# A change to a kernel

A Trainium2 kernel in Tile for eight cores. Each change is traced through the code before it is run; then its result is given, and at the end why.

## The reference

~~~python
import math
import jax, jax.numpy as jnp
from jax import lax
import numpy as np
D_MODEL = 1024
BATCH = 1
SEQ = 512
DEPTH = 2
CONV_WIDTH = 512
CONV_KSIZE = 3
ATTN_HEADS = 8
HEAD_DIM = 64
ATTN_WIDTH = ATTN_HEADS * HEAD_DIM
IDX_HEADS = 8
IDX_DIM = 64
INDEX_TOPK = 256
Q_BLOCK = 128
ROPE_THETA = 10000.0
POOL_WINDOWS = (2, 4, 8, 16)
POOL_GROUPS = 4
POOL_WIDTH = 512
POOL_GROUP_DIM = POOL_WIDTH // POOL_GROUPS
N_BRANCHES = 3
RMS_EPS = 1e-6
IN_SPLITS = (CONV_WIDTH, CONV_WIDTH, CONV_WIDTH, CONV_WIDTH,
             ATTN_WIDTH, ATTN_WIDTH, ATTN_WIDTH, ATTN_WIDTH,
             IDX_HEADS * IDX_DIM, IDX_DIM, IDX_HEADS,
             POOL_WIDTH, POOL_WIDTH,
             N_BRANCHES * D_MODEL)
IN_WIDTH = 4 * CONV_WIDTH + 4 * ATTN_WIDTH + IDX_HEADS * IDX_DIM + IDX_DIM + IDX_HEADS + 2 * POOL_WIDTH + N_BRANCHES * D_MODEL
kernel_name = "hybrid_gated_conv_dsa_pool_trunk"
def rms_norm(x, g):
    xf = x.astype(jnp.float32)
    y = xf * lax.rsqrt(jnp.mean(xf * xf, axis=-1, keepdims=True) + RMS_EPS)
    return (y * g.astype(jnp.float32)).astype(x.dtype)
def split_columns(p):
    out = []
    off = 0
    for n in IN_SPLITS:
        out.append(p[..., off:off + n])
        off += n
    return out
def rope_tables(seq_len, dim):
    inv = 1.0 / (ROPE_THETA ** (jnp.arange(0, dim, 2, dtype=jnp.float32) / dim))
    ang = jnp.arange(seq_len, dtype=jnp.float32)[:, None] * inv[None, :]
    return jnp.cos(ang), jnp.sin(ang)
def apply_rope(x, cos, sin):
    xf = x.astype(jnp.float32)
    half = xf.shape[-1] // 2
    x1, x2 = xf[..., :half], xf[..., half:]
    c, s = cos[None, :, None, :], sin[None, :, None, :]
    return jnp.concatenate([x1 * c - x2 * s, x2 * c + x1 * s], axis=-1).astype(x.dtype)
def short_conv_mixer(b, c, xin, gate, conv_w, w_out):
    S = xin.shape[1]
    z = c * xin
    zp = jnp.pad(z, ((0, 0), (CONV_KSIZE - 1, 0), (0, 0)))
    y = conv_w[0] * zp[:, 0:S]
    for j in range(1, CONV_KSIZE):
        y = y + conv_w[j] * zp[:, j:j + S]
    y = b * y * jax.nn.silu(gate)
    return y @ w_out
def sparse_attention_mixer(q, k, v, gate, iq, ik, iw, q_g, k_g, cos, sin, w_out):
    B, S, _ = q.shape
    q = apply_rope(rms_norm(q.reshape(B, S, ATTN_HEADS, HEAD_DIM), q_g), cos, sin)
    k = apply_rope(rms_norm(k.reshape(B, S, ATTN_HEADS, HEAD_DIM), k_g), cos, sin)
    v = v.reshape(B, S, ATTN_HEADS, HEAD_DIM)
    iq = apply_rope(iq.reshape(B, S, IDX_HEADS, IDX_DIM), cos, sin)
    ik = apply_rope(ik[:, :, None, :], cos, sin)[:, :, 0, :]
    top_k = min(INDEX_TOPK, S // 4)
    nb = S // Q_BLOCK
    def to_blocks(a):
        return jnp.swapaxes(a.reshape((B, nb, Q_BLOCK) + a.shape[2:]), 0, 1)
    starts = jnp.arange(nb, dtype=jnp.int32) * Q_BLOCK
    key_pos = jnp.arange(S, dtype=jnp.int32)
    def block_fn(args):
        qb, iqb, iwb, t0 = args
        tq = t0 + jnp.arange(Q_BLOCK, dtype=jnp.int32)
        sc = jnp.einsum('bqhd,bsd->bqhs', iqb, ik).astype(jnp.float32) * (IDX_DIM ** -0.5)
        score = jnp.einsum('bqhs,bqh->bqs', jax.nn.relu(sc), iwb.astype(jnp.float32)) * (IDX_HEADS ** -0.5)
        admissible = key_pos[None, :] <= tq[:, None]
        score = jnp.where(admissible[None], score, -jnp.inf)
        _, idx = lax.top_k(score, top_k)
        valid = idx <= tq[None, :, None]
        k_sel = jax.vmap(lambda kb, ib: kb[ib])(k, idx)
        v_sel = jax.vmap(lambda vb, ib: vb[ib])(v, idx)
        s = jnp.einsum('bqhd,bqkhd->bhqk', qb, k_sel).astype(jnp.float32) * (HEAD_DIM ** -0.5)
        s = jnp.where(valid[:, None], s, -jnp.inf)
        p = jax.nn.softmax(s, axis=-1).astype(v.dtype)
        return jnp.einsum('bhqk,bqkhd->bqhd', p, v_sel)
    o = lax.map(block_fn, (to_blocks(q), to_blocks(iq), to_blocks(iw), starts))
    o = jnp.swapaxes(o, 0, 1).reshape(B, S, ATTN_WIDTH)
    return (o * jax.nn.silu(gate)) @ w_out
def pool_mixer(u, gate, pool_w, pool_scale, w_out):
    B, S, _ = u.shape
    ug = u.reshape(B, S, POOL_GROUPS, POOL_GROUP_DIM)
    cs = jnp.cumsum(ug.astype(jnp.float32), axis=1)
    t = jnp.arange(S)
    means = []
    for gi, w in enumerate(POOL_WINDOWS):
        c = cs[:, :, gi]
        lagged = jnp.pad(c, ((0, 0), (w, 0), (0, 0)))[:, :S]
        cnt = jnp.minimum(t + 1, w).astype(jnp.float32)[None, :, None]
        means.append((c - lagged) / cnt)
    pooled = (jnp.stack(means, axis=2) - ug.astype(jnp.float32)).astype(u.dtype)
    mixed = jnp.einsum('bsgc,gcd->bsgd', pooled, pool_w).reshape(B, S, POOL_WIDTH)
    y = mixed * pool_scale * jax.nn.silu(gate)
    return y @ w_out
def setup_float32(seed: int = 0) -> dict:
    key = jax.random.key(0)
    ks = jax.random.split(key, 13)
    f32 = jnp.float32
    L = DEPTH
    return {
        "x": jax.random.normal(ks[0], (BATCH, SEQ, D_MODEL), f32),
        "norm_g": 1.0 + 0.1 * jax.random.normal(ks[1], (L, D_MODEL), f32),
        "w_in": jax.random.normal(ks[2], (L, D_MODEL, IN_WIDTH), f32) * D_MODEL ** -0.5,
        "conv_w": jax.random.normal(ks[3], (L, CONV_KSIZE, CONV_WIDTH), f32) * CONV_KSIZE ** -0.5,
        "w_out_conv": jax.random.normal(ks[4], (L, CONV_WIDTH, D_MODEL), f32) * CONV_WIDTH ** -0.5,
        "q_norm_g": 1.0 + 0.1 * jax.random.normal(ks[5], (L, HEAD_DIM), f32),
        "k_norm_g": 1.0 + 0.1 * jax.random.normal(ks[6], (L, HEAD_DIM), f32),
        "w_out_attn": jax.random.normal(ks[7], (L, ATTN_WIDTH, D_MODEL), f32) * ATTN_WIDTH ** -0.5,
        "pool_w": jax.random.normal(ks[8], (L, POOL_GROUPS, POOL_GROUP_DIM, POOL_GROUP_DIM), f32) * POOL_GROUP_DIM ** -0.5,
        "pool_scale": 1.0 + 0.1 * jax.random.normal(ks[9], (L, POOL_WIDTH), f32),
        "w_out_pool": jax.random.normal(ks[10], (L, POOL_WIDTH, D_MODEL), f32) * POOL_WIDTH ** -0.5,
        "w_o": jax.random.normal(ks[11], (L, D_MODEL, D_MODEL), f32) * D_MODEL ** -0.5,
    }
def reference_float32(x, norm_g, w_in, conv_w, w_out_conv, q_norm_g, k_norm_g, w_out_attn, pool_w, pool_scale, w_out_pool, w_o):
    B, S, D = x.shape
    cos, sin = rope_tables(S, HEAD_DIM)
    for l in range(DEPTH):
        h = rms_norm(x, norm_g[l])
        p = h @ w_in[l]
        (cb, cc, cx, cgate, q, k, v, agate, iq, ik, iw, pu, pgate, mgate) = split_columns(p)
        y_a = short_conv_mixer(cb, cc, cx, cgate, conv_w[l], w_out_conv[l])
        y_b = sparse_attention_mixer(q, k, v, agate, iq, ik, iw, q_norm_g[l], k_norm_g[l], cos, sin, w_out_attn[l])
        y_c = pool_mixer(pu, pgate, pool_w[l], pool_scale[l], w_out_pool[l])
        g = jax.nn.sigmoid(mgate.reshape(B, S, N_BRANCHES, D))
        merged = g[:, :, 0] * y_a + g[:, :, 1] * y_b + g[:, :, 2] * y_c
        x = x + merged @ w_o[l]
    return x
_drawn_inputs = setup_float32
def setup_float32(seed=0):
    import zlib
    import numpy as np
    out = dict(_drawn_inputs(seed))
    spreads = {}
    factors = {'q_norm_g': 6.33, 'k_norm_g': 7.092}
    for name, (base, spread) in spreads.items():
        noise = np.random.default_rng([zlib.crc32(name.encode()), seed]).standard_normal(out[name].shape)
        drawn = base * np.exp(spread * noise) if base else spread * noise
        out[name] = __import__('jax').numpy.asarray(drawn.astype(out[name].dtype))
    for name, factor in factors.items():
        out[name] = (out[name] * factor).astype(out[name].dtype)
    return out
def setup_inputs():
    return {k: jnp.asarray(v).astype(jnp.bfloat16) for k, v in setup_float32(0).items()}
def reference(**inputs):
    out = reference_float32(**{k: v.astype(jnp.float32) for k, v in inputs.items()})
    return jax.tree.map(lambda v: v.astype(jnp.bfloat16), out)
~~~

## The kernel

This version passes the check below. Parts that the changes do not touch are left out, as marked.

~~~python
from contextlib import nullcontext
import math
import numpy as np
import ml_dtypes
from concourse import mybir
import concourse.bass as bass
from concourse.libnrt import CoreAddress, logical_to_physical_core_id, get_dma_mask_from_physical as mask
A = mybir.AluOpType
F = mybir.ActivationFunctionType
X = mybir.AxisListType
bf = mybir.dt.bfloat16
f16 = mybir.dt.float16
f32 = mybir.dt.float32
f8 = mybir.dt.float16
G = [list(range(8))]
NEG = -1e30
def input_shard_spec():
    return {"x": (None, ("core_a", "core_b", "hbm"), None)}
def _tables():
    inv = 1.0 / (10000.0 ** (np.arange(0, 64, 2, dtype=np.float32) / np.float32(64)))
    ang = np.arange(512, dtype=np.float32)[:, None] * inv[None, :].astype(np.float32)
    c, s = np.cos(ang).T, np.sin(ang).T
    C = np.concatenate([c, c, c, c], 0).astype(np.float32)
    S = np.concatenate([-s, s, -s, s], 0).astype(np.float32)
    t = np.arange(512)
    mask = np.zeros((8, 128, 256), ml_dtypes.bfloat16)
    for r in range(8):
        q = r * 64 + np.arange(64)
        for a in range(2):
            mask[r, 64 * a:64 * a + 64] = np.where(t[None, 256 * a:256 * a + 256] <= q[:, None], 0.0, NEG)
    band = np.zeros((8, 128, 272), np.float16)
    tp = np.arange(128)
    for r in range(8):
        w = (2, 4, 8, 16)[r // 2]
        d = tp[None, :] - tp[:, None]
        inw = (d >= 0) & (d < w)
        cnt = np.minimum(tp + 1, w).astype(np.float64)
        band[r, :, 0:128] = inw / cnt[None, :] - (d == 0)
        band[r, :, 128:256] = inw / float(w) - (d == 0)
        d2 = np.arange(16)[None, :] + 128 - tp[:, None]
        band[r, :, 256:272] = (d2 < w) / float(w)
    tm = lambda z: np.ascontiguousarray(z[:64].T.reshape(4, 128, 64).transpose(1, 0, 2)).astype(np.float32)
    rope = np.ascontiguousarray(np.concatenate([tm(C)[:, :, 0:32], tm(S)], 2))
    core = np.concatenate([C.reshape(128, 8, 64).transpose(1, 0, 2), S.reshape(128, 8, 64).transpose(1, 0, 2)], 2)
    return np.ascontiguousarray(core).astype(np.float32), np.eye(128).astype(ml_dtypes.bfloat16), band, rope, mask
def kernel(tc, ins, outs):
    nc = tc.nc
# ... lines 48 to 56 left out
    with tc.sbuf_pool(name="cst", bufs=1) as K, tc.sbuf_pool(name="wts", bufs=1) as W, \
            tc.sbuf_pool(name="act", bufs=1) as P, tc.sbuf_pool(name="tmp", bufs=1) as T, \
            tc.psum_pool(name="psc", bufs=4) as QS, tc.psum_pool(name="ppj", bufs=4) as QP:
        def ld(shape, src, dt, name, pool=K):
            t = pool.tile(shape, dt, name=name)
            nc.sync.dma_start(out=t[:], in_=src)
            return t
        def exchange(dst, src, stream, behind=None, **pat):
            slots = 22 if not opened else 1
            opened.append(stream)
            with (tc.issue_after(behind.ins) if behind is not None else nullcontext()), tc.collective(replica_groups=G, shared_outs=[dst], sems=slots, stream=f"{stream}{len(opened)}") as cc:
                r = cc.sems[-1]
                inc = cc.remote_dma_broadcast_einops(dst, src, remote_sem=r, **pat)
                trig.append(cc.triggers[-1])
                return cc.wait_inc(r, inc, acquire=[dst])
        mhalf = K.tile([128, 8], f32, name="mhalf")
        nc.vector.memset(mhalf[:], -0.5)
        warmed = T.tile([128, 1], f32, name="warmed")
        nc.scalar.activation(out=warmed[:], in_=mhalf[:, 0:1], func=F.Square)
        hh = P.tile([128, 8, 64], f16, name="hh")
        nc.vector.memset(hh[:], 0.0)
        ones = K.tile([128, 1], f32, name="ones")
        nc.vector.memset(ones[:], 1.0)
        idb = K.tile([128, 128], bf, name="idb")
        nc.scalar.dma_start(out=idb[:], in_=dident[:, :])
        x_own = K.tile([64, 1024], bf, name="x_own", tag="xown")
        nc.sync.dma_start(out=x_own[:], in_=ins["x"][0])
        stg0 = K.tile([16, 128], bf, name="stg0")
        nc.scalar.dma_start(out=stg0[:], in_=ins["norm_g"][:, :].rearrange("l (k p) -> (l k) p", p=128))
        pid_act = nc.scalar.partition_id()
        tb = K.tile([128, 128], f32, name="tb")
        nc.scalar.dma_start(out=tb[:], in_=dcore[bass.ds(pid_act, 1)].rearrange("a p f -> (a p) f"))
        gnr = K.tile([1, 2, 2, 64], bf, name="gnr")
        onesb = K.tile([1, 128], bf, name="onesb")
        nc.vector.memset(onesb[:], 1.0)
        Co, So = tb[:, 0:64], tb[:, 64:128]
        cmt = K.tile([128, 256], bf, name="cmt")
        cmask = cmt[:]
        idt = K.tile([128, 128], f32, name="idt")
        nc.gpsimd.tensor_copy(idt[:], idb[:])
        permt = K.tile([128, 128], f32, name="permt")
        hv2 = lambda z: z.rearrange("p (g h d) -> p g h d", g=2, h=2)
        nc.gpsimd.tensor_copy(hv2(permt[:]), hv2(idt[:])[:, :, ::-1, :])
        selt = K.tile([128, 2, 64], f16, name="selt")
        stg = K.tile([32, 128], bf, name="stg")
        nc.vector.memset(stg[:], 0.0)
        gnb = K.tile([128, 2, 2, 64], bf, name="gnb")
        chain = []
        opened = []
        trig = []
        gate = [None]
        deep = [3]
        def stream(dst, src):
            depth = deep[0]
            d = nc.sync.dma_start(out=dst, in_=src)
            if len(chain) >= depth:
                after(d, chain[-depth])
            if gate[0] is not None:
                after(d, gate[0])
                gate[0] = None
            chain.append(d)
        def after(d, e):
            tc.add_manual_dep(d.ins, e.ins.name, mybir.DependencyInfo(mybir.DependencyClass.Sync, mybir.DependencyReason.DATA), reason="pace")
# ... lines 120 to 122 left out
        def load(l, *names):
            w, wi = wl[l], w_in[l]
            def piece(t, lo, start, n, k0=0, k1=8):
                src = wi[:, k0:k1, start:start + n] if isinstance(start, int) else wi[:, k0:k1, bass.ds(start, n)]
                stream(t[:, k0:k1, lo:lo + n], src)
            for nm in names:
                if nm == "idx":
                    w["ikw"] = W.tile([128, 8, 72], bf, name=f"wikw{l}")
                    w["idx"] = W.tile([128, 8, 512], bf, name=f"widx{l}", tag="widxA" if l == 0 else "widxB")
                    w["ikr"] = W.tile([128, 8, 2, 64], bf, name=f"wikr{l}", tag="wikr")
                    piece(w["ikw"], 0, 4608, 72)
                    for k, k1 in ((0, 2), (2, 4), (4, 6), (6, 8)) if l == 0 else ((0, 2), (2, 4), (4, 8)):
                        piece(w["idx"], 0, 4096, 512, k, k1)
                elif nm in ("kq", "cA", "cB", "ag"):
                    w[nm] = W.tile([128, 8, 128], bf, name=f"w{nm}{l}")
                    for i, c in enumerate({"kq": (2560, 2048), "cA": (512, 0), "cB": (1024, 1536), "ag": (3584, 5192)}[nm]):
                        piece(w[nm], 64 * i, pid * 64 + c, 64)
                elif nm == "uv":
                    w["uv"] = W.tile([128, 8, 192], bf, name=f"wuv{l}")
                    piece(w["uv"], 0, grp * 128 + 4680, 128)
                elif nm == "v":
                    piece(w["uv"], 128, pid * 64 + 3072, 64)
                elif nm == "mg":
                    w["mg"] = W.tile([128, 8, 384], bf, name=f"wmg{l}")
                    piece(w["mg"], 0, pid * 384 + 5704, 384)
                elif nm == "pw":
                    w["pw"] = W.tile([128, 64], bf, name=f"wpw{l}")
                    stream(w["pw"][:], ins["pool_w"][l, bass.ds(grp, 1), :, bass.ds(half * 64, 64)].rearrange("g c d -> (g c) d"))
                else:
                    key = {"oc": "w_out_conv", "op": "w_out_pool", "oa": "w_out_attn", "oa2": "w_out_attn"}.get(nm, "w_o")
                    lo, hi = {"wo": (0, l), "wo2": (l, 7), "wo3": (7, 8), "oa": (0, 3 + l), "oa2": (3, 4)}.get(nm, (0, 4))
                    if key == "w_o":
                        src = ins[key][l].rearrange("(k p) n -> p k n", p=128)
                    else:
                        src = ins[key][l].rearrange("(p k) n -> p k n", k=4)
                    if nm == "wo2" and not l:
                        w["wo"] = W.tile([128, 8, 1024], bf, name="wwo")
                    elif lo == 0:
                        w[nm] = W.tile([128, 8 if nm == "wo" else 4, 1024], bf, name=f"w{nm}")
                    for k in range(lo, hi):
                        stream(w[nm[:2]][:, k], src[:, k])
        def rotate(l):
            eng = nc.gpsimd
            src, dst = wl[l]["ikw"][:, :, 0:64], wl[l]["ikr"]
            eng.tensor_copy(dst[:, :, 0, :], src)
            eng.tensor_copy(dst[:, :, 1, :].rearrange("p k (h d) -> p k h d", h=2), src.rearrange("p k (h d) -> p k h d", h=2)[:, :, ::-1, :])
# ... lines 169 to 172 left out
        ropet = K.tile([128, 4, 96], f32, name="ropet")
# ... lines 174 to 176 left out
        bandt = K.tile([128, 272], f16, name="bandt")
        def small_tables():
            nc.sync.dma_start(out=stg[18:24, 0:64], in_=ins["conv_w"][:, :, bass.ds(pid * 64, 64)].rearrange("l j c -> (l j) c"))
            nc.sync.dma_start(out=stg[24:26, 64:128], in_=ins["pool_scale"][:, bass.ds(pid * 64, 64)])
            nc.sync.dma_start(out=bandt[:], in_=dband[bass.ds(pid, 1)].rearrange("a p f -> (a p) f"))
        jt = QS.tile([128, 512], f32, name="sc")
        def keep(n, pt, src=hh):
            for _ in range(n):
                nc.tensor.matmul(pt[:], src[:, 0:2, :].rearrange("p a b -> p (a b)"), src[:].rearrange("p a b -> p (a b)"), start=True, stop=True)
        fl = lambda z: z.rearrange("p a b -> p (a b)")
        keep(6, jt)
        gt = K.tile([128, 32], f32, name="gt")
        xT = K.tile([128, 8, 64], f32, name="xT0")
        rotate(0)
        id16 = K.tile([128, 128], f16, name="id16")
        id2 = K.tile([128, 128], f16, name="id2")
        idh = K.tile([128, 128], f16, name="idh")
        def idents():
            nc.gpsimd.tensor_scalar(out=id16[:], in0=idt[:], scalar1=0.5, scalar2=None, op0=A.mult)
            nc.gpsimd.tensor_scalar(out=id2[:], in0=idt[:], scalar1=2.0, scalar2=None, op0=A.mult)
            for a in range(2):
                nc.gpsimd.tensor_scalar(out=selt[:, a, :], in0=idt[:, 64 * a:64 * a + 64], scalar1=1024.0, scalar2=None, op0=A.mult)
            nc.gpsimd.tensor_copy(idh[:], idt[:])
        def tables0():
            pg2 = QP.tile([128, 32], bf, name="pj")
            nc.tensor.transpose(pg2[:], stg[:], idb[0:32, 0:32])
            nc.scalar.activation(out=gt[:, 16:32], in_=pg2[:, 16:32], func=F.Copy, scale=0.5)
            for i in range(6):
                nc.scalar.activation(out=cdiag[:, i, :], in_=idt[0:64, 0:64], func=F.Copy, scale=gt[0:64, 18 + i:19 + i])
        def tables(l):
            nc.gpsimd.tensor_scalar(out=gnb[:, l, 1, :], in0=gnb[:, l, 1, :], scalar1=0.125, scalar2=None, op0=A.mult)
            for i in range(2):
                nc.gpsimd.tensor_tensor(out=rg[:, l, 0, :, i, :].rearrange("p b (h d) -> p b h d", h=2), in0=ropet[:, :, 0:32].unsqueeze(2).to_broadcast([128, 4, 2, 32]), in1=gnb[:, l, i, :].rearrange("p (h d) -> p h d", h=2).unsqueeze(1).to_broadcast([128, 4, 2, 32]), op=A.mult)
                gr = gnb[:, l, i, :].rearrange("p (h d) -> p h d", h=2)[:, ::-1, :]
                nc.gpsimd.tensor_tensor(out=rg[:, l, 1, :, i, :].rearrange("p b (h d) -> p b h d", h=2), in0=ropet[:, :, 32:96].rearrange("p b (h d) -> p b h d", h=2), in1=gr.unsqueeze(1).to_broadcast([128, 4, 2, 32]), op=A.mult)
        rg = K.tile([128, 2, 2, 4, 2, 64], f32, name="rg")
        cdiag = K.tile([64, 6, 64], f16, name="cdiag")
        def layer(l, xT):
            w = wl[l]
            last = l == 1
            xg = T.tile([128, 8, 64], f32, name="xg", tag="f", bufs=6)
            xh = P.tile([128, 8, 64], f16, name="xh")
            xl = P.tile([128, 8, 64], f16, name="xl")
            hs = [slice(0, 4), slice(4, 8)]
            gl = gt[:, l * 8:l * 8 + 8]
            jt2 = QS.tile([128, 512], f32, name="sc")
            if not last:
                px = QP.tile([128, 8, 64], bf, name="pj")
                for k in range(8):
                    nc.tensor.transpose(px[:, k, :], x_own[:, k * 128:(k + 1) * 128], idb[0:64, 0:64])
                pg = QP.tile([128, 16], bf, name="pj")
                nc.tensor.transpose(pg[:], stg0[:], idb[0:16, 0:16])
                nc.vector.tensor_copy(gt[:, 0:16], pg[:])
            ssum = T.tile([64, 1], f32, name="ssum")
            if last:
                sq = T.tile([128, 8, 64], f32, name="sq", tag="f", bufs=6)
                pst = QP.tile([64, 1], f32, name="pj")
# ... lines 234 to 238 left out
            else:
                pst = ssum
                sq = T.tile([64, 1024], bf, name="sq", tag="f", bufs=6)
                nc.scalar.activation(out=sq[:], in_=x_own[:], func=F.Square, accum_out=ssum[:])
            ms = T.tile([64, 1], f32, name="ms")
            rs = T.tile([64, 1], f32, name="rs")
            def rstd():
                nc.vector.tensor_scalar(out=ms[:], in0=pst[:], scalar1=1.0 / 1024, scalar2=1e-6, op0=A.mult, op1=A.add)
                nc.gpsimd.tensor_tensor(out=rs[:], in0=ms[:], in1=mhalf[0:64, 0:1], op=A.pow)
# ... lines 248 to 261 left out
            pik = QP.tile([128, 64], f32, name="pj")
# ... lines 263 to 265 left out
            k1 = T.tile([64, 64], f32, name="k1")
            nc.vector.tensor_tensor(out=k1[:], in0=pik[0:64, :], in1=Co[0:64, :], op=A.mult)
            k2 = T.tile([64, 64], f32, name="k2")
            nc.vector.tensor_tensor(out=k2[:], in0=pik[64:128, :], in1=So[64:128, :], op=A.mult)
            nc.vector.tensor_tensor(out=k1[:], in0=k1[:], in1=k2[:], op=A.add)
            pis = [QS.tile([128, 2, 64], f32, name="sc") for _ in range(2)]
            p32 = T.tile([128, 4, 64], f32, name="p32")
            piw = QP.tile([128, 8], f32, name="pj")
            prs = QP.tile([128, 64], f32, name="pj")
            def iproj(ks, j2):
                for k in ks:
                    for j in range(2):
                        for n, hx in enumerate((xh, xl)):
                            c = (2 * j2 + j) * 128
                            nc.tensor.matmul(pis[j2][:, j, :], wx[:, k, c:c + 128], hx[:, k, :], start=k + j + n == 0, stop=k + j + n == 9)
            def iweights(n):
                hx = (xh, xl)[n]
                for k in range(8):
                    for par in range(2):
                        nc.tensor.matmul(piw[64 * par:64 * par + 64, :], hx[:, k, :], w["ikw"][:, k, 64:72], start=n + k == 0, stop=n + k == 8)
# ... lines 286 to 289 left out
            def prot(hf):
                jj = slice(2 * hf, 2 * hf + 2)
                prots[hf] = QS.tile([128, 2, 64], f32, name="sc")
                nc.scalar.copy(out=p32[:, jj], in_=pis[hf][:])
                nc.tensor.matmul(fl(prots[hf][:]), permt[:], fl(p32[:, jj]), start=True, stop=True)
# ... lines 295 to 306 left out
            k3 = T.tile([128, 64], f32, name="k3")
            for a in range(2):
                nc.vector.tensor_tensor(out=k3[64 * a:64 * a + 64, :], in0=k1[:], in1=prs[64 * a:64 * a + 64, :], op=A.mult)
            ikx = P.tile([128, 2, 64], f16, name="ikx")
            nc.vector.tensor_copy(ikx[:, 0, :], k3[:])
            nc.vector.tensor_tensor(out=ikx[:, 1, :], in0=k3[:], in1=ikx[:, 0, :], op=A.subtract)
            IK = P.tile([128, 2, 8, 64], f16, name="IK")
            exchange(IK[:], ikx[:], "ik", repeat="R p c t -> S p c R t")
            gate[0] = nc.vector.tensor_tensor(out=hh[:], in0=xg[:], in1=prs[:].unsqueeze(1).to_broadcast([128, 8, 64]), op=A.mult)
            hT = P.tile([128, 8, 8, 64], f16, name="hT", tag="hT")
# ... lines 317 to 330 left out
            if last:
                with tc.issue_after(trig[-1].ins):
                    xb = K.tile([128, 8, 64], f16, name="xb", tag="xown")
# ... lines 334 to 339 left out
            t1 = T.tile([128, 4, 64], f32, name="t1")
            t2 = T.tile([128, 4, 64], f32, name="t2")
            iqx = P.tile([128, 2, 4, 64], f16, name="iqx")
            iwa = P.tile([128, 8], f32, name="iwa")
            def fold_t(ks, pt):
                for k in ks:
                    nc.tensor.transpose(pt[:, k, :], w["uv"][:, k, 0:128], idb[:])
                return pt
            def fold_c(pt):
                wuT = T.tile([128, 8, 128], bf, name="wuT", tag="f", bufs=6)
                for h in range(2):
                    nc.scalar.copy(out=wuT[:, 4 * h:4 * h + 4], in_=pt[:, 4 * h:4 * h + 4])
                return wuT
            put = QP.tile([128, 8, 128], bf, name="pj") if last else None
# ... lines 354 to 365 left out
            V = lambda o, a, b, op: nc.vector.tensor_tensor(out=o, in0=a, in1=b, op=op)
# ... lines 367 to 386 left out
            for h in range(8):
                j, r0 = h // 2, 64 * (h % 2)
                ps = QS.tile([128, 256], f32, name="sc")
# ... lines 390 to 392 left out
                rl = T.tile([128, 256], f32, name="rl", bufs=3)
                nc.scalar.activation(out=rl[:], in_=ps[:], func=F.Relu)
                nacc = T.tile([128, 256], f32, name=f"acc{h % 2}", bufs=2)
# ... lines 396 to 404 left out
                if not last and h == 3:
                    pgn = QP.tile([128, 256], f32, name="pj")
                    nc.tensor.matmul(pgn[:], onesb[:], gnr[:].rearrange("p l i d -> p (l i d)"), start=True, stop=True)
                    nc.scalar.copy(out=gnb[:].rearrange("p l i d -> p (l i d)"), in_=pgn[:])
                    with tc.issue_after(trig[-1].ins):
                        tables(0)
            sco = P.tile([128, 256], f32, name="sco")
            nc.vector.tensor_tensor(out=sco[:], in0=accs[0], in1=accs[1], op=A.add)
            wk = T.tile([128, 256], f32, name="wk")
            top = T.tile([128, 128], f32, name="top")
            cur = sco
            for i in range(16):
                nc.vector.max(out=top[:, 8 * i:8 * i + 8], in_=cur[:])
                if i < 15:
                    nc.vector.match_replace(out=wk[:], in_to_replace=top[:, 8 * i:8 * i + 8], in_values=cur[:], imm_value=-3e38)
                    cur = wk
            mx = T.tile([64, 128], f32, name="mx")
            nc.vector.scalar_tensor_tensor(out=mx[:], in0=top[0:64, :], scalar=-1e29, in1=top[64:128, ::-1], op0=A.max, op1=A.max)
            thr = T.tile([128, 1], f32, name="thr")
            for a in range(2):
                nc.vector.tensor_reduce(out=thr[64 * a:64 * a + 64, :], in_=mx[:], axis=X.X, op=A.min)
            mb = P.tile([128, 256], f16, name="mb")
            mbi = nc.vector.tensor_scalar(out=mb[:], in0=sco[:], scalar1=thr[:], scalar2=-28672.0, op0=A.is_lt, op1=A.mult)
            def proj(nm, c0=0, ks=range(8), pt=None):
                if pt is None:
                    pt = QP.tile([128, 512], f32, name="pj")
                for k in ks:
                    nc.tensor.matmul(pt[:], w[nm][:, k, c0:c0 + 128], hTf[:, k, :], start=k == 0, stop=k == 7)
                return pt
            pk = QP.tile([128, 4, 2, 64], f32, name="pj")
            for i in range(4):
                for k in range(8):
                    nc.tensor.matmul(fl(pk[:, i]), hTf[:, k, 128 * i:128 * i + 128], w["kq"][:, k, :], start=k == 0, stop=k == 7)
            wuT = fold_c(put) if last else None
            kqs = T.tile([128, 4, 2, 64], f32, name="kqs", tag="f", bufs=6)
            nc.scalar.copy(out=kqs[:], in_=pk[:])
            mss = T.tile([128, 4, 2], f32, name="mss")
            junk = T.tile([128, 64], f32, name="junk")
            wuT = wuT or fold_c(fold_t(range(8), QP.tile([128, 8, 128], bf, name="pj")))
            wpp = W.tile([128, 8, 64], f16, name="wpp")
            vus = [P.tile([128, 4, 64], f16, name=f"vu{a}") for a in range(2)]
            def vu(a):
                pv = QP.tile([128, 4, 64], f32, name="pj")
                for i in range(4):
                    for k in range(8):
                        nc.tensor.matmul(pv[:, i, :], hTf[:, k, 128 * i:128 * i + 128], wpp[:, k, :] if a else w["uv"][:, k, 128:192], start=k == 0, stop=k == 7)
                nc.scalar.copy(out=vus[a][:], in_=pv[:])
            vu(0)
            pwp = QP.tile([128, 8, 64], f32, name="pj")
            for k in range(8):
                nc.tensor.matmul(pwp[:, k, :], wuT[:, k, :], w["pw"][:], start=True, stop=True)
            nc.scalar.copy(out=wpp[:], in_=pwp[:])
            for i in range(4):
                for b in range(2):
                    nc.scalar.activation(out=junk[:], in_=kqs[:, i, b, :], func=F.Square, accum_out=mss[:, i, b:b + 1])
            pa = proj("ag")
            ms2 = T.tile([128, 4, 2], f32, name="ms2")
            nc.gpsimd.tensor_scalar(out=ms2[:], in0=mss[:], scalar1=1.0 / 64, scalar2=1e-6, op0=A.mult, op1=A.add)
            rss = T.tile([128, 4, 2], f32, name="rss")
            nc.gpsimd.tensor_tensor(out=fl(rss[:]), in0=fl(ms2[:]), in1=mhalf[:], op=A.pow)
            u1 = T.tile([128, 4, 2, 64], f32, name="u1", tag="f", bufs=6)
            nc.gpsimd.tensor_tensor(out=u1[:], in0=kqs[:], in1=rg[:, l, 0], op=A.mult)
            u2 = T.tile([128, 4, 2, 64], f32, name="u2", tag="f", bufs=6)
            hv = lambda z: z.rearrange("p b a (h d) -> p (b a) h d", h=2)
            nc.gpsimd.tensor_tensor(out=hv(u2[:]), in0=hv(kqs[:])[:, :, ::-1, :], in1=hv(rg[:, l, 1]), op=A.mult)
            nc.gpsimd.tensor_tensor(out=u1[:], in0=u1[:], in1=u2[:], op=A.add)
            nc.gpsimd.tensor_tensor(out=u1[:], in0=u1[:], in1=rss[:].unsqueeze(3).to_broadcast([128, 4, 2, 64]), op=A.mult)
            kqx = T.tile([128, 4, 5, 64], f16, name="kqx")
            ta = T.tile([128, 512], f16, name="ta")
            nc.scalar.activation(out=ta[:], in_=pa[:], func=F.Tanh, scale=0.5)
            pas = T.tile([128, 512], f16, name="pas")
            nc.scalar.copy(out=pas[:], in_=pa[:])
            nc.scalar.activation(out=ta[:], in_=ta[:], func=F.Copy, bias=1.0)
            vu(1)
            pA = proj("cA")
            if not last:
                tables0()
            pB = proj("cB")
            pm = QP.tile([128, 512], f32, name="pj")
            for i in range(4):
                nc.tensor.matmul(pm[64:128, 128 * i:128 * i + 128], vus[1][:, i, :], bandt[:, 0:128] if i == 0 else bandt[:, 128:256], start=True, stop=i == 0)
                if i:
                    nc.tensor.matmul(pm[64:128, 128 * i:128 * i + 16], vus[1][:, i - 1, :], bandt[:, 256:272], start=False, stop=True)
            pms = T.tile([128, 512], f16, name="pms")
            nc.scalar.copy(out=kqx[:, :, 0:4:2, :], in_=u1[:])
            nc.gpsimd.tensor_tensor(out=kqx[:, :, 4:2:-1, :], in0=u1[:], in1=kqx[:, :, 0:4:2, :], op=A.subtract)
            nc.scalar.copy(out=kqx[:, :, 1, :], in_=u1[:, :, 0, :])
            nc.scalar.activation(out=pms[64:128, :], in_=pm[64:128, :], func=F.Copy, scale=gt[64:128, 24 + l:25 + l])
            sg = T.tile([128, 512], f16, name="sg")
            nc.gpsimd.tensor_tensor(out=sg[:], in0=ta[:], in1=pas[:], op=A.mult)
            yc = P.tile([128, 512], f16, name="yc")
            yci = nc.gpsimd.tensor_tensor(out=yc[64:128, :], in0=pms[64:128, :], in1=sg[64:128, :], op=A.mult)
            YC = P.tile([128, 4, 64], f16, name="YC")
            exchange(YC[:], yc[64:128, :], "yc", behind=yci, rearrange="R (b k) (S t) -> S (R b) k t", sizes={"b": 16})
            cA = T.tile([128, 512], f32, name="cA", tag="f", bufs=6)
            nc.scalar.copy(out=cA[:], in_=pA[:])
            mgs = [P.tile([128, 512], f16, name=f"mg{b}") for b in range(3)]
            def mgt(b, pt):
                nc.scalar.activation(out=mgs[b][:], in_=pt[:], func=F.Tanh, scale=0.5)
            pmg0 = proj("mg", 0)
            pkT = QP.tile([128, 2, 512], f16, name="pj")
            pkL = QP.tile([64, 512], f16, name="pj")
            for i in range(4):
                for a in range(2):
                    nc.tensor.transpose(pkT[:, a, 128 * i:128 * i + 128], kqx[:, i, 2 * a:2 * a + 2, :].rearrange("p a d -> p (a d)"), idh[:])
            for i in range(4):
                nc.tensor.transpose(pkL[:, 128 * i:128 * i + 128], kqx[:, i, 4, :], idh[:])
            kqT = P.tile([128, 2, 512], f16, name="kqT")
            klT = P.tile([64, 512], f16, name="klT")
            cB = T.tile([128, 512], f32, name="cB", tag="f", bufs=6)
            nc.scalar.copy(out=cB[:], in_=pB[:])
            tg = T.tile([128, 512], f16, name="tg")
            nc.scalar.activation(out=tg[64:128, :], in_=pB[64:128, :], func=F.Tanh, scale=0.5)
            nc.scalar.activation(out=tg[64:128, :], in_=tg[64:128, :], func=F.Copy, bias=1.0)
            mgt(0, pmg0)
            nc.scalar.copy(out=kqT[:], in_=pkT[:])
            nc.scalar.copy(out=klT[:], in_=pkL[:])
            z = T.tile([128, 514], f16, name="z")
            nc.gpsimd.memset(z[:, 0:2], 0.0)
            nc.gpsimd.tensor_tensor(out=z[:, 2:514], in0=cA[:], in1=cB[:], op=A.mult)
            gb = T.tile([64, 512], f16, name="gb")
            gbi = nc.gpsimd.tensor_tensor(out=gb[:], in0=tg[64:128, :], in1=z[64:128, 2:514], op=A.mult)
            MG = P.tile([128, 8, 3, 64], f16, name="MG")
            MGq = MG[:].rearrange("p r j t -> p (r j t)")
            def mgx(b, behind):
                exchange(MG[:, :, b, :], mgs[b][:], f"mg{b}", behind=behind, rearrange="R p (S t) -> S p R t")
            MB = P.tile([128, 8, 256], f16, name="MB")
            gate[0] = mbi
            deep[0] = 3
            for a in range(2):
                exchange(MB[64 * a:64 * a + 64], mb[64 * a:64 * a + 64, :], f"mb{a}", behind=gbi, repeat="R p f -> S p R f")
            load(l, *(("wo2",) if last else ("oa2", "wo2")))
            pmg2 = proj("mg", 256)
            pc = QP.tile([64, 512], f32, name="pj")
            for j in range(3):
                nc.tensor.matmul(pc[:], cdiag[:, 3 * l + j, :], z[0:64, j:j + 512], start=j == 0, stop=j == 2)
            pcs = T.tile([64, 512], f16, name="pcs")
            nc.scalar.copy(out=pcs[:], in_=pc[:])
            ya = P.tile([64, 512], f16, name="ya")
            yai = nc.gpsimd.tensor_tensor(out=ya[:], in0=pcs[:], in1=gb[:], op=A.mult)
            YA = P.tile([128, 4, 64], f16, name="YA")
            exchange(YA[:], ya[:], "ya", behind=yai, rearrange="R (b k) (S t) -> S (R b) k t", sizes={"b": 16})
            mgx(0, yai)
            pss = {}
            order = (1, 0, 3, 2)
            for i in order:
                n = 128 * (i + 1)
                pss[i] = QS.tile([128, 512], f32, name="sc")
                nc.tensor.matmul(pss[i][:, 0:n], kqT[:, 1, 128 * i:128 * i + 128], kqT[:, 0, 0:n], start=True, stop=False)
            for i in order:
                n = 128 * (i + 1)
                nc.tensor.matmul(pss[i][:, 0:n], kqT[0:64, 1, 128 * i:128 * i + 128], klT[:, 0:n], start=False, stop=False)
            pmg1 = QP.tile([128, 512], f32, name="pj")
            fill = iter(range(8))
            def mg1(n):
                for _ in range(n):
                    k = next(fill)
                    nc.tensor.matmul(pmg1[:], w["mg"][:, k, 128:256], hTf[:, k, :], start=k == 0, stop=k == 7)
            pre = 1 if last else 0
            for a in range(2):
                mg1(pre)
                for i in order[2 * a:] if a else order:
                    c1 = min(256, 128 * (i + 1) - 256 * a)
                    for par in range(2):
                        nc.tensor.matmul(pss[i][64 * par:64 * par + 64, 256 * a:256 * a + c1], selt[0:64 + 64 * a, a, :], MB[0:64 + 64 * a, 2 * i + par, 0:c1], start=False, stop=a == i // 2)
            mgt(2, pmg2)
            mgx(2, yai)
            nms, pes, rsums, ptl, pTs = {}, {}, {}, {}, {}
            def amax(i):
                n = 128 * (i + 1)
                nms[i] = T.tile([128, 1], f32, name="nm", bufs=4)
                nc.vector.tensor_reduce(out=nms[i][:], in_=pss[i][:, 0:n], axis=X.X, op=A.max, negate=True)
                pes[i] = T.tile([128, n], f16, name=f"pe{i}")
                rsums[i] = T.tile([128, 1], f32, name="rsum", bufs=4)
                nc.scalar.activation(out=pes[i][:], in_=pss[i][:, 0:n], func=F.Exp, bias=nms[i][:], scale=1.0, accum_out=rsums[i][:])
            def adiag(i):
                ri = T.tile([128, 1], f32, name="ri", bufs=4)
                nc.vector.reciprocal(ri[:], rsums[i][:])
                dg = T.tile([128, 128], f16, name="dg", bufs=4)
                nc.vector.tensor_scalar(out=dg[:], in0=id16[:], scalar1=ri[:], scalar2=None, op0=A.mult)
                pt = QP.tile([128, 4, 128], f32, name="pj") if i > 1 else QS.tile([128, 4, 128], f32, name="sc")
                ptl[i] = pt[:, 0:i + 1]
                for k in range(i + 1):
                    nc.tensor.matmul(ptl[i][:, k, :], pes[i][:, 128 * k:128 * k + 128], dg[:], start=True, stop=True)
            yo = P.tile([64, 512], f16, name="yo")
            def apv(i):
                c = slice(128 * i, 128 * i + 128)
                pv = QS.tile([64, 128], f32, name="sc")
                for k in range(i + 1):
                    nc.tensor.matmul(pv[:], vus[0][:, k, :], pTs[i][:, k, :], start=k == 0, stop=k == i)
                return nc.vector.tensor_tensor(out=yo[:, c], in0=pv[:], in1=sg[0:64, c], op=A.mult)
            def oproj(wt, y, d0, n):
                po = QP.tile([128, n, 64], f32, name="pj")
                for d in range(n):
                    for k in range(4):
                        nc.tensor.matmul(po[:, d, :], wt[:, k, 128 * (d0 + d):128 * (d0 + d) + 128], y[:, k, :], start=k == 0, stop=k == 3)
                return po
            def gated(b, po, mm, c):
                nc.vector.scalar_tensor_tensor(out=mm[:, c], in0=MGq[:, 512 * b:512 * b + 512][:, c], scalar=1.0, in1=fl(po[:]), op0=A.add, op1=A.mult)
            def tcopy(i, copy=nc.scalar.copy):
                pTs[i] = T.tile([128, i + 1, 128], f16, name=f"pT{i}")
                copy(out=pTs[i][:], in_=ptl[i])
            for i in order:
                amax(i)
            mg1(6 - 2 * pre)
            pos2 = [oproj(w["op"], YC, 0, 4)] if last else []
            adiag(1)
            adiag(0)
            mg1(1)
            adiag(3)
            mg1(1)
            adiag(2)
            tcopy(1)
            tcopy(3)
            tcopy(0, nc.vector.tensor_copy)
            tcopy(2, nc.vector.tensor_copy)
            mgt(1, pmg1)
            mgx(1, yai)
            for i in order:
                gate[0] = apv(i)
            YB = P.tile([128, 4, 64], f16, name="YB")
            exchange(YB[:], yo[:], "yb", rearrange="R (b k) (S t) -> S (R b) k t", sizes={"b": 16})
            deep[0] = 6
            load(l, "wo3")
            if not last:
                load(1, "idx", "uv", "kq")
            mms = [T.tile([128, 512], f16, name=f"mm{b}", tag="f", bufs=6) for b in range(3)]
            mer = T.tile([128, 512], f16, name="mac", tag="f", bufs=6)
            mrg = T.tile([128, 8, 64], f16, name="mrg", tag="pooled")
            cs = [slice(0, 256), slice(256, 512)]
            pos2 = [pos2[hf] if hf < len(pos2) else oproj(w["op"], YC, 4 * hf, 4) for hf in range(2)]
            def merge(eng, out_t, a, b, c):
                return eng.tensor_tensor(out=out_t[:, c], in0=a[:, c], in1=b[:, c], op=A.add)
            mrgf = fl(mrg[:])
            pos = [oproj(w["oc"], YA, 4 * hf, 4) for hf in range(2)]
            if last:
                pws = [QS.tile([128, 256], f32, name="sc") for _ in range(2)]
            def residual(g):
                for k in range(2):
                    for hf in range(2):
                        nc.tensor.matmul(pws[g][64 * hf:64 * hf + 64, 128 * k:128 * k + 128], xb[:, 4 * hf + 2 * g + k, :], id2[:], start=k == 0, stop=False)
            for hf, c in enumerate(cs):
                gated(2, pos2[hf], mms[2], c)
                gated(0, pos[hf], mms[0], c)
                mri = merge(nc.gpsimd, mer, mms[0], mms[2], c)
            if not last:
                with tc.issue_after(mri.ins):
                    rotate(1)
            pos = [oproj(w["oa"], YB, 4 * hf, 4) for hf in range(2)]
            qs = [slice(0, 128), slice(128, 256)]
            for c in qs:
                nc.vector.scalar_tensor_tensor(out=mms[1][:, c], in0=MGq[:, 512:1024][:, c], scalar=1.0, in1=fl(pos[0][:])[:, c], op0=A.add, op1=A.mult)
            for c in qs:
                merge(nc.vector, mrgf, mms[1], mer, c)
            gated(1, pos[1], mms[1], cs[1])
            merge(nc.vector, mrgf, mms[1], mer, cs[1])
            if not last:
                xn = K.tile([128, 8, 64], f32, name="xT1")
                pws = [QP.tile([128, 4, 64], f32, name="pj") for _ in range(2)]
# ... lines 664 to 668 left out
                for dh in range(2):
                    nc.vector.scalar_tensor_tensor(out=xn[:, 4 * dh:4 * dh + 4], in0=pws[dh][:], scalar=0.5, in1=xT[:, 4 * dh:4 * dh + 4], op0=A.mult, op1=A.add)
                return xn
            xo = P.tile([128, 2, 256], bf, name="xo")
            residual(0)
            residual(1)
            for g in range(2):
                for k in range(8):
                    for hf in range(2):
                        c = 512 * hf + 256 * g
                        nc.tensor.matmul(pws[g][64 * hf:64 * hf + 64, :], mrg[:, k, :], w["wo"][:, k, c:c + 256], start=False, stop=k == 7)
                nc.scalar.activation(out=xo[:, g], in_=pws[g][:], func=F.Copy, scale=0.5)
            return xo
        def finish(xo):
            with tc.collective(replica_groups=G, shared_outs=[OX[:, :, 1:8]], sems=2, stream="out") as cc:
                for arm in tc.SwitchCoreId([ET.Pool], n=128):
                    rank = arm.logical % 8
                    if not rank:
                        cc.wait_entry_barrier(synchronizes=[])
                        total = 0
# ... lines 689 to 692 left out
                        continue
                    to = phys(arm, 0)
                    pa = CoreAddress.from_physical(to)
                    for g in range(2):
                        cc.remote_dma(OX[:, g, rank, :], xo[:, g], remote_sem=cc.sems[g], pid=pa.pnc, routing_id=pa.rid, dma_engine_mask=mask(phys(arm, rank), to))
            ov = out[0].rearrange("(r t) (h c) -> h t r c", t=64, h=2)
            for g in range(2):
                nc.vector.tensor_copy(OX[:, g, 0, :], xo[:, g])
            for g in range(2):
                for hf in range(2):
                    nc.sync.dma_start(out=ov[hf][:, :, 256 * g:256 * g + 256], in_=OX[64 * hf:64 * hf + 64, g])
        def phys(arm, r):
            return logical_to_physical_core_id(arm.logical - arm.logical % 8 + r, arm.node_id_4)
        ET = mybir.EngineType
        with tc.manual_schedule(engines={ET.PE, ET.DVE, ET.Activation, ET.SP}):
            x1 = layer(0, xT)
            OXt = W.tile([128, 8, 512], bf, name="OX", tag="widxA")
            OX = OXt[:].rearrange("p a b -> p (a b)").rearrange("p (g r c) -> p g r c", g=2, r=8)
# ... lines 711 to 713 left out
~~~

## The check

Each version is built for the chip and then run in the instruction-level simulator with its race detector on. The run must end, and the outputs must be finite and agree with the reference within bounds. A version can fail by a data race, a semaphore race, a deadlock, NaN or inf, wrong values, a read of memory that it has not written, or a refusal by the build. The simulator fills memory that was never written with NaN and refuses most reads of bytes that still belong to an earlier tile. Tile gives a tile its slot at its first write; tiles of one tag take their slots in the order in which the code first writes them, while other ready work may be reordered; a deadlock over slots is found when the kernel is built.

## Change 1, to the kernel above

~~~diff
--- before.py
+++ after.py
@@ -62,7 +62,7 @@
             nc.sync.dma_start(out=t[:], in_=src)
             return t
         def exchange(dst, src, stream, behind=None, **pat):
-            slots = 22 if not opened else 1
+            slots = 21 if not opened else 1
             opened.append(stream)
             with (tc.issue_after(behind.ins) if behind is not None else nullcontext()), tc.collective(replica_groups=G, shared_outs=[dst], sems=slots, stream=f"{stream}{len(opened)}") as cc:
                 r = cc.sems[-1]
@@ -531,8 +531,11 @@
             MB = P.tile([128, 8, 256], f16, name="MB")
             gate[0] = mbi
             deep[0] = 3
-            for a in range(2):
+            split = last
+            for a in range(2) if split else ():
                 exchange(MB[64 * a:64 * a + 64], mb[64 * a:64 * a + 64, :], f"mb{a}", behind=gbi, repeat="R p f -> S p R f")
+            if not split:
+                exchange(MB[:], mb[:], "mb", behind=gbi, repeat="R p f -> S p R f")
             load(l, *(("wo2",) if last else ("oa2", "wo2")))
             pmg2 = proj("mg", 256)
             pc = QP.tile([64, 512], f32, name="pj")
@@ -546,7 +549,7 @@
             exchange(YA[:], ya[:], "ya", behind=yai, rearrange="R (b k) (S t) -> S (R b) k t", sizes={"b": 16})
             mgx(0, yai)
             pss = {}
-            order = (1, 0, 3, 2)
+            order = (1, 0, 3, 2) if split else (3, 2, 1, 0)
             for i in order:
                 n = 128 * (i + 1)
                 pss[i] = QS.tile([128, 512], f32, name="sc")
@@ -560,16 +563,21 @@
                 for _ in range(n):
                     k = next(fill)
                     nc.tensor.matmul(pmg1[:], w["mg"][:, k, 128:256], hTf[:, k, :], start=k == 0, stop=k == 7)
-            pre = 1 if last else 0
-            for a in range(2):
-                mg1(pre)
-                for i in order[2 * a:] if a else order:
+            pre = (2 if split else 3) if last else 0
+            mg1(pre)
+            def sel(todo):
+                for i, a in todo:
                     c1 = min(256, 128 * (i + 1) - 256 * a)
                     for par in range(2):
                         nc.tensor.matmul(pss[i][64 * par:64 * par + 64, 256 * a:256 * a + c1], selt[0:64 + 64 * a, a, :], MB[0:64 + 64 * a, 2 * i + par, 0:c1], start=False, stop=a == i // 2)
+            if split:
+                sel([(i, 0) for i in order] + [(3, 1), (2, 1)])
+            else:
+                sel([(3, 0), (3, 1), (2, 0), (2, 1), (1, 0), (0, 0)])
             mgt(2, pmg2)
             mgx(2, yai)
             nms, pes, rsums, ptl, pTs = {}, {}, {}, {}, {}
+            front, back = order[:2], order[2:]
             def amax(i):
                 n = 128 * (i + 1)
                 nms[i] = T.tile([128, 1], f32, name="nm", bufs=4)
@@ -577,22 +585,30 @@
                 pes[i] = T.tile([128, n], f16, name=f"pe{i}")
                 rsums[i] = T.tile([128, 1], f32, name="rsum", bufs=4)
                 nc.scalar.activation(out=pes[i][:], in_=pss[i][:, 0:n], func=F.Exp, bias=nms[i][:], scale=1.0, accum_out=rsums[i][:])
-            def adiag(i):
-                ri = T.tile([128, 1], f32, name="ri", bufs=4)
-                nc.vector.reciprocal(ri[:], rsums[i][:])
-                dg = T.tile([128, 128], f16, name="dg", bufs=4)
-                nc.vector.tensor_scalar(out=dg[:], in0=id16[:], scalar1=ri[:], scalar2=None, op0=A.mult)
-                pt = QP.tile([128, 4, 128], f32, name="pj") if i > 1 else QS.tile([128, 4, 128], f32, name="sc")
-                ptl[i] = pt[:, 0:i + 1]
+            def atrans(i):
+                ptl[i] = (QS if i in front else QP).tile([128, 4, 128], f16, name="sc" if i in front else "pj")
                 for k in range(i + 1):
-                    nc.tensor.matmul(ptl[i][:, k, :], pes[i][:, 128 * k:128 * k + 128], dg[:], start=True, stop=True)
+                    nc.tensor.transpose(ptl[i][:, k, :], pes[i][:, 128 * k:128 * k + 128], idh[:])
+            ris = {}
+            def recip(i):
+                ris[i] = T.tile([128, 1], f16, name="ri", bufs=4)
+                with nc.allow_low_precision(reason="one rounding of the row scale to the f16 of the weights it multiplies"):
+                    nc.vector.reciprocal(ris[i][:], rsums[i][:])
+            def spread(i):
+                nc.tensor.matmul(rb[:, 128 * i:128 * i + 128], ris[i][:].to_broadcast([128, 64]), idh[:], start=True, stop=True)
             yo = P.tile([64, 512], f16, name="yo")
+            sgr = T.tile([64, 512], f32, name="sgr")
+            def both(pair):
+                return slice(128 * min(pair), 128 * max(pair) + 128)
+            def gates(pair):
+                c = both(pair)
+                nc.vector.tensor_tensor(out=sgr[:, c], in0=rb[:, c], in1=sg[0:64, c], op=A.mult)
             def apv(i):
-                c = slice(128 * i, 128 * i + 128)
-                pv = QS.tile([64, 128], f32, name="sc")
                 for k in range(i + 1):
-                    nc.tensor.matmul(pv[:], vus[0][:, k, :], pTs[i][:, k, :], start=k == 0, stop=k == i)
-                return nc.vector.tensor_tensor(out=yo[:, c], in0=pv[:], in1=sg[0:64, c], op=A.mult)
+                    nc.tensor.matmul(pv[:, 128 * i:128 * i + 128], vus[0][:, k, :], pTs[i][:, k, :], start=k == 0, stop=k == i)
+            def yout(pair):
+                c = both(pair)
+                return nc.vector.tensor_tensor(out=yo[:, c], in0=pv[:, c], in1=sgr[:, c], op=A.mult)
             def oproj(wt, y, d0, n):
                 po = QP.tile([128, n, 64], f32, name="pj")
                 for d in range(n):
@@ -603,25 +619,40 @@
                 nc.vector.scalar_tensor_tensor(out=mm[:, c], in0=MGq[:, 512 * b:512 * b + 512][:, c], scalar=1.0, in1=fl(po[:]), op0=A.add, op1=A.mult)
             def tcopy(i, copy=nc.scalar.copy):
                 pTs[i] = T.tile([128, i + 1, 128], f16, name=f"pT{i}")
-                copy(out=pTs[i][:], in_=ptl[i])
+                copy(out=pTs[i][:], in_=ptl[i][:, 0:i + 1])
             for i in order:
                 amax(i)
-            mg1(6 - 2 * pre)
+            mg1(6 - pre)
+            for i in front:
+                atrans(i)
             pos2 = [oproj(w["op"], YC, 0, 4)] if last else []
-            adiag(1)
-            adiag(0)
+            for i in front:
+                recip(i)
+                tcopy(i, nc.vector.tensor_copy)
+            atrans(back[0])
+            tcopy(back[0])
+            rb = QS.tile([64, 512], f32, name="sc")
+            pv = QS.tile([64, 512], f32, name="sc")
+            for i in front:
+                spread(i)
+            gates(front)
             mg1(1)
-            adiag(3)
+            atrans(back[1])
+            tcopy(back[1])
+            for i in front:
+                apv(i)
+            for i in back:
+                recip(i)
+            yout(front)
+            for i in back:
+                spread(i)
+            gates(back)
             mg1(1)
-            adiag(2)
-            tcopy(1)
-            tcopy(3)
-            tcopy(0, nc.vector.tensor_copy)
-            tcopy(2, nc.vector.tensor_copy)
             mgt(1, pmg1)
             mgx(1, yai)
-            for i in order:
-                gate[0] = apv(i)
+            for i in back:
+                apv(i)
+            gate[0] = yout(back)
             YB = P.tile([128, 4, 64], f16, name="YB")
             exchange(YB[:], yo[:], "yb", rearrange="R (b k) (S t) -> S (R b) k t", sizes={"b": 16})
             deep[0] = 6
~~~

### Trace

1. The diff, hunk by hunk.
 - `slots` of the first exchange goes from 22 to 21.
 - Layer 0 sends `MB` as one 128-partition exchange; layer 1 keeps two halves.
 - `order` becomes (3,2,1,0) in layer 0 and stays (1,0,3,2) in layer 1.
 - The mask matmuls go through `sel`; `pre` becomes 0 or 2.
 - `front` and `back` are added.
 - `adiag` (matmul against a diagonal `dg` made from `id16`) becomes `atrans` (a plain f16 transpose with `idh`), `recip`, `spread` (into `rb`), `gates` (into `sgr`), and `apv`/`yout` on one shared `pv` bank.
 - The calls are reordered. `ri` is now f16, `dg` disappears, `sgr` (2 KiB) is new. `rb` joins `pv` in tag "sc".

2. Semaphore count. Printed exchanges per layer are ik, yc, mb0, mb1, ya, mg0, mg2, mg1, yb: nine. Layer 0 now has eight, so the total falls by one, and 22 to 21 falls by one too. Each exchange waits on its own `cc.sems[-1]` with the `inc` of its own broadcast. The stream name carries `len(opened)`, so names stay distinct. No increment is shared.

3. The joined mask exchange. `mb` is [128, 256], `MB` is [128, 8, 256], and the pattern "R p f -> S p R f" holds for p = 128 as for 64. `mb` is fully written by `mbi` with `thr` for both halves. `sel` reads `MB[0:64 + 64 * a, 2 * i + par, 0:c1]`: for (3,1), c1 = min(256, 512-256) = 256; for (2,1), 128; for (0,0), 128. All bytes come through `acquire=[dst]`.
 Each `pss[i]` must get `stop` on its last mask matmul: `a == i // 2` gives a = 1 for i = 3, 2 and a = 0 for i = 1, 0. Both `sel` lists put the stopping pair last for every i. This closes.

4. The `mg1` count. Layer 0: 0 + 6 + 1 + 1 = 8. Layer 1: 2 + 4 + 1 + 1 = 8. `fill` holds 8, `stop` falls on k = 7, and the last call precedes `mgt(1, pmg1)`.

5. PSUM slots of "sc" (4). The four `pss` tiles take all of them. The next first writes are ptl[front0], ptl[front1], rb, pv. Each needs one `pss` to be released by its max and its Exp, both issued by `amax` before, in `order`. In layer 0 the release order is 3, 2, 1, 0. `rb` is first written by `spread` and `pv` later by `apv`, the order of their `tile()` calls. The PE instructions needed by an Exp, the `sel` matmuls among them, are ahead of these and already issued.

6. Slots of "pj" (4). Layer 0 in order: pmg2, pc, pmg1, ptl[back0], ptl[back1]; `pc` and `pmg2` are released by `pcs` and `mgt(2)` earlier on ACT. Layer 1 adds pos2[0] before the two ptl tiles: pmg2, pc, pmg1, pos2[0], then the slots of pmg2 and pc again. pos2[0] waits for `gated`, which needs later work, yet pmg1 and the ptl tiles come free through ACT first. Question: can PE, DVE and ACT wait in a ring? PE `spread(front)` needs DVE `recip`, which precedes `gates`; DVE `gates(front)` needs only `spread(front)`; PE `apv(front)` needs the DVE copies that precede `gates`; DVE `yout(front)` needs `apv(front)`, issued before PE's `spread(back)`; `spread(back)` needs `recip(back)`, placed before `yout(front)`. No ring.

7. Operands. The transpose goes f16 to f16, and the Trainium skill's PSUM page says transposes write the input dtype uncast. The run of 128 is even and starts at a multiple of 256 bytes, so pairs are aligned. `spread` has stationary [128, 64] (broadcast) and moving [128, 128], giving [64, 128]: matches `rb[:, 128i:128i+128]`. `gates` and `yout` have one PSUM input each on VectorE. The f16 reciprocal stands inside `allow_low_precision`. Row sums are at least about 1, so `ri` is at most about 1: no overflow.

8. Accumulation in shared banks. `pv` holds four column blocks, each a closed group (`start=k == 0`, `stop=k == i`) run one after another. A later `start` clears bits of the bank, not data, per the Trainium skill's PSUM page, so finished blocks survive. `rb` blocks are single matmuls. DVE reads of one block against PE writes of another touch the same bank, but Tile serializes same-bank accesses of two engines. `both((1,0))` is 0:256 and `both((3,2))` is 256:512, so each read covers written columns only.

9. Values. What did the removed `dg` contribute? `dg[:] = id16[:] * ri`, and `idents` sets `id16` to `idt` times 0.5. So the old `ptl` was p/2, with p the normalized weights.
 What cancels that half? `ta` becomes tanh(a/2) + 1 and `sg` = ta * pas, that is (1 + tanh(a/2)) * a = 2 silu(a). Old `yo` = (p/2)·v · 2 silu = p·v·silu, as the reference demands.
 The same half in the other two branches is in `tables0`: `gt[:, 16:32]` is copied with `scale=0.5`, feeding `cdiag` and the `pms` scale.

10. Is the half put back in the new code? `atrans` uses `idh`, a copy of `idt` with value 1. `pTs` is an unscaled copy. `recip` is 1/rsum. `spread` multiplies by `idh`: rb[m, q] = sum over p of ri[p]·I[p,q] = ri[q], factor 1. `gates`: sgr = ri · 2 silu. `yout`: yo = (unnormalized p·v) · ri · 2 silu = 2 · p·v·silu. `vu(0)` copies v with no scale. `gated(1, ...)` has scalar 1.0 as for branches 0 and 2, and the final `scale=0.5` is the sigmoid's half shared by all three branches. Among the printed lines nothing reads `id16` any longer. The attention branch therefore enters `mrg` doubled in both layers.

11. Size. With v of unit order, one branch of three doubled changes `merged` by a whole y_b term; the sharpened q and k gains keep the softmax peaked, so y_b is not averaged away. Layer 1 then works on the wrong `x` as well. That is far above f16 rounding.

12. Weighing. Synchronization, slots and operands close in steps 2 to 8; values stay finite. The lost factor 0.5 holds on every schedule. The forecast is a run that ends with finite outputs that disagree with the reference.

Verdict before the run: it gives wrong values (chance of passing: 4 in 100).

### Result

The version gave wrong values.

~~~text
AssertionError: relative error 5.344253e-01 > 2e-2
assert 0.5344253087318078 < 0.02
~~~

## Trying a fix

Steps 9 to 11 found this: `rb` carries ri instead of ri/2, so `yo` enters the merge doubled, hence relative error 0.534 against the bound 0.02. A repair must supply one exact factor 0.5 to both layers; `id16` in `spread` does so without a new instruction.

~~~diff
--- before.py
+++ after.py
@@ -596,5 +596,5 @@
                     nc.vector.reciprocal(ris[i][:], rsums[i][:])
             def spread(i):
-                nc.tensor.matmul(rb[:, 128 * i:128 * i + 128], ris[i][:].to_broadcast([128, 64]), idh[:], start=True, stop=True)
+                nc.tensor.matmul(rb[:, 128 * i:128 * i + 128], ris[i][:].to_broadcast([128, 64]), id16[:], start=True, stop=True)
             yo = P.tile([64, 512], f16, name="yo")
             sgr = T.tile([64, 512], f32, name="sgr")
~~~

With `id16` as moving operand, `rb` is ri/2, `sgr` is ri times silu and `yo` is p·v·silu, as before the change. `id16` has the shape and dtype of `idh` and is written by `idents`, so no slot, count or order changes. Halving is exact in the f32 result. The remaining risk is the f16 rounding of `ri`, about one part in 2048 at most, far below 2e-2, or a second fault that the wrong values hid. Chance of passing: 93 in 100.

The patched version passed the check.

The run confirms the patch, which was not run on a chip: with the half back in `rb` the outputs agree within bounds and no second fault showed. It cures the fault and gives up nothing of the change, since `spread` keeps its instruction count and order. Multiplying by 0.5 in `gates` or `yout` would do as well. The run does not test the changed slots and exchanges apart from each other.

## Why change 1 failed

The deciding rule is the kernel's own arithmetic, no chip rule: `sg` is 2 silu(a), so exactly one factor 0.5 has to meet it somewhere in the attention branch before the merge. Before the change `dg`, built from `id16`, carried that factor into every transposed weight. `cdiag` and the `pms` scale keep their own halves through `gt`, so only this branch doubled. A chip computing the same products would give the same doubled branch.

The trace in hindsight. The forecast was right, decided by steps 9 and 10, which followed the factor from `id16` through `sg` to `yo`. Step 6 is false in "pos2[0] waits for `gated`, which needs later work": pos2[0] waits for a slot and for `YC`; it is its release that waits for `gated`. That pos2[0] takes the fourth slot is true and harmless, since the run reached the comparison. Step 11's peaked softmax is a guess, not needed. The failing run already showed that the version builds, runs and ends with a finite wrong output; the patched version passed with the same semaphores and slots, which settles the questions over them for this check.

To carry over. When a change replaces a matmul against a scaled diagonal by a plain transpose and a separate row scale, look up the constant in the removed identity and check that some new operand still carries it.
